# A change to a kernel

A Trainium2 kernel in Tile for eight cores. Each change is traced through the code before it is run; then its result is given, and at the end why.

## The inputs

From the reference program:

~~~python
D_MODEL = 1024
BATCH = 1
SEQ = 512
DEPTH = 2
N_MIXERS = 2
EPS = 1e-6
LRU_WIDTH = 1280
LRU_BLOCKS = 10
LRU_BLOCK_W = LRU_WIDTH // LRU_BLOCKS
LRU_CONV = 4
LRU_C = 8.0
N_HEADS = 16
HEAD_DIM = 64
N_KV = 4
GROUP = N_HEADS // N_KV
N_BRANCH = 3
CMP_BLOCK = 32
CMP_STRIDE = 16
CMP_HIDDEN = 256
SEL_BLOCK = 64
N_SELECT = 8
WINDOW = 512
Q_BLOCK = 64
FORCED_BONUS = 1e4
NEG = -1e30
Q_COLS = N_HEADS * HEAD_DIM
KV_COLS = 2 * N_KV * HEAD_DIM
NSA_IN = Q_COLS + N_BRANCH * KV_COLS + N_BRANCH * N_HEADS
D_FF = 3072
FFN_CONV = 3
kernel_name = "hybrid_rglru_nsa_convffn"
~~~

The reference program's inputs, by name, type and shape, before any split over the cores:

~~~text
x: bfloat16 [1, 512, 1024]
lru_norm_g: bfloat16 [1, 1024]
lru_w_in: bfloat16 [1, 1024, 2560]
lru_conv_w: bfloat16 [1, 4, 1280]
lru_conv_b: bfloat16 [1, 1280]
lru_gate_w: bfloat16 [1, 2, 10, 128, 128]
lru_gate_b: bfloat16 [1, 2, 1280]
lru_a_param: bfloat16 [1, 1280]
lru_w_out: bfloat16 [1, 1280, 1024]
nsa_norm_g: bfloat16 [1, 1024]
nsa_w_in: bfloat16 [1, 1024, 2608]
nsa_cmp_pos: bfloat16 [1, 2, 32, 64]
nsa_cmp_w1: bfloat16 [1, 2, 2048, 256]
nsa_cmp_b1: bfloat16 [1, 2, 256]
nsa_cmp_w2: bfloat16 [1, 2, 256, 64]
nsa_w_out: bfloat16 [1, 1024, 1024]
ffn_norm_g: bfloat16 [2, 1024]
ffn_w_in: bfloat16 [2, 1024, 6144]
ffn_conv_w: bfloat16 [2, 3, 3072]
ffn_conv_b: bfloat16 [2, 3072]
ffn_w_out: bfloat16 [2, 3072, 1024]
final_norm_g: bfloat16 [1024]
~~~

## The kernel

This version passes the check below. Parts that the changes do not touch are left out, as marked.

~~~python
from contextlib import ExitStack
import numpy as np
import ml_dtypes
import concourse.bass as bass
import concourse.tile as tile
from concourse import mybir
BF = mybir.dt.bfloat16
F32 = mybir.dt.float32
A = mybir.AluOpType
AF = mybir.ActivationFunctionType
X = mybir.AxisListType.X
GROUPS = [list(range(8))]
ALLC = ("core_a", "core_b", "hbm")
S = 512
N = 256
# ... lines 16 to 29 left out
def _consts():
    ident = np.eye(128, dtype=np.float32)
# ... lines 32 to 53 left out
    return ident.astype(bf16), cb, kaug, caug, np.ascontiguousarray(qaug.reshape(112, S))
def kernel(tc, ins, outs):
    E = mybir.EngineType
    with tc.manual_schedule(engines={E.PE, E.Activation, E.DVE, E.Pool}):
        _body(tc, ins, outs)
def _body(tc, ins, outs):
    nc = tc.nc
    out = outs[0]
# ... lines 62 to 67 stand in the diff
                        nc.inline_tensor(qaugn, name="qan"))
    es = ExitStack()
    W = es.enter_context(tc.sbuf_pool(name="W", bufs=1))
    R = es.enter_context(tc.sbuf_pool(name="R", bufs=1))
    wk = es.enter_context(tc.sbuf_pool(name="wk", bufs=2))
    ps = es.enter_context(tc.psum_pool(name="ps", bufs=1))
    def MM(shape=(128, N), dt=F32, tag="mm", name="mm"):
        return ps.tile(list(shape), dt, tag=tag, bufs=6 if tag == "mm" else 2, name=name)
    identt = W.tile([128, 128], BF, name="identt")
    cb = W.tile([128, 256], BF, name="cb")
    cf = W.tile([128, 257], F32, name="cf")
    ident = identt[:]
    tri, cmask = cb[:, 0:128], cb[:, 128:256].rearrange("p (q b) -> p q b", q=4)
    identf, onesf, valid = cf[:, 0:128], cf[:, 128:256], cf[:, 256:257]
    lwx = W.tile([128, 8, 256], BF, name="lwx")
    lwy = W.tile([128, 8, 256], BF, name="lwy")
    gw = W.tile([128, 2, 2, 128], BF, name="gw")
# ... lines 85 to 90 stand in the diff
    gcol = W.tile([128, 12], F32, name="gcol")
    fcw = W.tile([128, 2, 4, 3], BF, name="fcw")
    fcwf = W.tile([128, 2, 4, 3], F32, name="fcwf")
    apad = W.tile([128, 3, 2 + S], BF, name="apad")
    ru = [[R.tile([128, 8, N], BF, name=f"ru{c}{b}") for b in range(2)] for c in range(2)]
    rh = [[R.tile([128, 8, N], BF, name=f"rh{s}{c}") for c in range(2)] for s in range(3)]
    rs = [[R.tile([128, 8, 2], F32, name=f"rs{s}{c}") for c in range(2)] for s in range(3)]
    rm = [[R.tile([128, 8, N], BF, name=f"rm{c}{i}") for i in range(3)] for c in range(2)]
    ro = [R.tile([128, 8, N], BF, name=f"ro{c}") for c in range(2)]
# ... lines 100 to 110 stand in the diff
            sy.dma_start(out=dst[:, kk * 4:(kk + 1) * 4, :],
                         in_=lwi[0, kk * 512:(kk + 1) * 512, bass.ds(b0 + off, 256)].rearrange("(k p) c -> p k c", p=128))
    sy.dma_start(out=xt[0][:], in_=x[0, 0:128, :])
    sy.dma_start(out=identt[:], in_=id_d[:, :])
    for t in (1, 2, 3):
        sy.dma_start(out=xt[t][:], in_=x[0, t * 128:(t + 1) * 128, :])
    load_lw(lwx, 1280)
    grow = lp.tile([12, 128], BF, name="grow")
# ... lines 119 to 126 stand in the diff
    gp.dma_start(out=grow[10:11], in_=ins["nsa_norm_g"][0:1])
    for g in range(2):
        sy.dma_start(out=gw[:, g], in_=ins["lru_gate_w"][0, g, bass.ds((pid % 5) * 2, 2)].rearrange("b c d -> c b d"))
    load_lw(lwy, 0)
    xo = lp.tile([128, 4, 128], BF, name="xo")
    sy.dma_start(out=xo[:], in_=x[0, :, bass.ds(pid * 128, 128)].rearrange("(t p) c -> p t c", p=128))
    sy.dma_start(out=lwo[:], in_=ins["lru_w_out"][0].rearrange("(b p) d -> p b d", p=128))
    def ffn_loads(l):
        res = []
        for kk in range(4):
            for h in range(2):
                dst = fwi[l][h][:, kk * 2:(kk + 1) * 2, :]
                res.append((dst, ins["ffn_w_in"][l, kk * 256:(kk + 1) * 256, bass.ds(pid * 384 + 3072 * h, 384)].rearrange(
                    "(k p) c -> p k c", p=128), dst[0:1, 0, 0:1]))
        for hh in range(4):
            dst = fwo[l][:, hh * 2:hh * 2 + 2]
            res.append((dst.rearrange("p r i d -> p r (i d)"),
                        ins["ffn_w_out"][l, hh * 768:(hh + 1) * 768].rearrange("(r p i) d -> p r (i d)", p=128, i=3),
                        dst[0:1, 0, 0, 0:1]))
        return res
    for dst, src, _ in ffn_loads(0):
        sy.dma_start(out=dst, in_=src)
    for l in range(2):
# ... lines 150 to 155 stand in the diff
    def ag(dst, src, pat="R p f -> S p R f"):
        cc = state["cc"]
        sem = cc.sems[state["i"]]
        state["i"] += 1
        inc = cc.remote_dma_broadcast_einops(dst, src, remote_sem=sem, repeat=pat)
        cc.wait_inc(sem, inc, acquire=[dst])
    sc.preload_act_table_set("natural_log_exp_and_others")
    warm = lp.tile([128, 512], BF, name="warm")
    ve.memset(warm[:], 0.0)
    pw = MM([128, 512], name="pw")
    for _ in range(6):
        pe.matmul(pw[:], warm[:, 0:128], warm[:], start=True, stop=True)
    ve.memset(onesf, 1.0)
    ve.memset(valid, 1.0)
    ve.memset(valid[0:31], 0.0)
    ve.memset(mhalf[:], -0.5)
    ve.memset(oner[:], 1.0)
    ve.memset(onesb[:], 1.0 / 1024)
    xpad = lp.tile([128, 2, 3 + S], BF, name="xpad")
    ve.memset(xpad[:, :, 0:3], 0.0)
    ve.memset(apad[:, :, 0:2], 0.0)
    hs = lp.tile([128, 2, S], F32, name="hs")
    us = [W.tile([128, 2, N], BF, name=f"us{c}") for c in range(2)]
    xT = [lx.tile([128, 8, N], BF, name=f"xT{c}") for c in range(2)]
    pcol = lp.tile([128, 2, 5], F32, name="pcol")
    sp = lp.tile([128, 2, 3], F32, name="sp")
    cdiag = lp.tile([128, 2, 4, 128], BF, name="cdiag")
    def gain_cols():
        pg = MM([128, 12], BF, tag="aux", name="pg")
        pe.transpose(pg[:, 0:8], grow[0:8, :], ident[0:8, 0:8])
        ve.tensor_copy(gcol[:, 0:8], pg[:, 0:8])
    def gain_cols2():
        pg = MM([128, 12], BF, tag="aux", name="pg")
        pe.transpose(pg[:, 0:11], grow[0:11, :], ident[0:11, 0:11])
        ve.tensor_copy(gcol[:, 8:11], pg[:, 8:11])
    def lru_cols():
        pp = MM([128, 2, 6], BF, tag="aux", name="pp")
        for b in range(2):
            pe.transpose(pp[:, b, 0:5], prow[0:5, b * 128:(b + 1) * 128], ident[0:5, 0:5])
        ve.tensor_copy(pcol[:], pp[:, :, 0:5])
        ap_ = pcol[:, :, 4]
# ... lines 197 to 208 stand in the diff
        pts = [MM([128, 4, N], BF, name="ptx") for _ in range(2)]
        for t in range(2):
            for d in range(8):
                pe.transpose(pts[d // 4][:, d % 4, t * 128:(t + 1) * 128], xt[2 * c + t][:, d * 128:(d + 1) * 128], ident)
        return pts
    def x_ev(c, pts):
        for d in range(4):
# ... lines 216 to 225 stand in the diff
    def diag_bc(rc):
        dgs = []
        for t in range(2):
            dg = wk.tile([128, 128], F32, name="dg", bufs=4)
            ve.tensor_scalar(dg[:], identf, rc[:, t:t + 1], None, A.mult)
            dgs.append(dg)
        return dgs
    def mm_bc(dgs):
        pb = MM(tag="aux", name="pb")
        for t in range(2):
            pe.matmul(pb[:, t * 128:(t + 1) * 128], onesf, dgs[t][:], start=True, stop=True)
        rb = wk.tile([128, N], F32, name="rb")
        sc.activation(rb[:], pb[:], AF.Copy)
        return rb
    def proj(w, c, b):
        p = MM(name="plx")
        for k in range(8):
            pe.matmul(p[:], w[:, k, b * 128:(b + 1) * 128], xT[c][:, k, :], start=(k == 0), stop=(k == 7))
        return p
    xc = [[lp.tile([128, N], BF, name=f"xc{c}{b}") for b in range(2)] for c in range(2)]
    tg = [lp.tile([128, 2, 2, N], F32, name=f"tg{c}") for c in range(2)]
    av = [lp.tile([128, 2, N], F32, name=f"av{c}") for c in range(2)]
    vv = [lp.tile([128, 2, N], F32, name=f"vv{c}") for c in range(2)]
    bx = [lp.tile([128, 2, N], BF, name=f"bx{c}") for c in range(2)]
    yb = [lp.tile([128, 2, N], BF, name=f"yb{c}") for c in range(2)]
    def x_evac(c, pxs, rb):
        o = c * N
        for b in range(2):
            ve.tensor_tensor(xpad[:, b, 3 + o:3 + o + N], pxs[b][:], rb[:], A.mult)
    def conv_b(c, b):
        o = c * N
        pc = MM(name="pc")
        for k in range(4):
            pe.matmul(pc[:], cdiag[:, b, k, :], xpad[:, b, o + k:o + k + N], start=(k == 0), stop=False)
        pe.matmul(pc[:], brow[0:1, 2, b * 128:(b + 1) * 128], oner[:], start=False, stop=True)
        sc.activation(xc[c][b][:], pc[:], AF.Copy)
    LLt = [lp.tile([128, 2, N], F32, name=f"LL{c}") for c in range(2)]
    def gate_b(c, b):
        pgt = MM([128, 2, N], name="pgt")
        for g in range(2):
            pe.matmul(pgt[:, g, :], gw[:, g, b, :], xc[c][b][:], start=True, stop=False)
            pe.matmul(pgt[:, g, :], brow[0:1, g, b * 128:(b + 1) * 128], oner[:], start=False, stop=True)
        sc.activation(tg[c][:, b], pgt[:], AF.Tanh, scale=0.5)
        ve.tensor_scalar(LLt[c][:, b], tg[c][:, b, 0, :], 1.0, sp[:, b, 2:3], A.add, A.mult)
    def gates2(c):
        a2 = vv[c]
        th = lp.tile([128, 2, N], F32, name="th", bufs=1)
        sc.activation(a2[:], LLt[c][:], AF.Exp, scale=2.0)
        sc.activation(th[:], LLt[c][:], AF.Tanh, scale=-1.0)
        sc.activation(av[c][:], LLt[c][:], AF.Exp)
        for b in range(2):
            ve.scalar_tensor_tensor(bx[c][:, b], tg[c][:, b, 1, :], 1.0, xc[c][b][:], A.add, A.mult)
        ve.scalar_tensor_tensor(vv[c][:], a2[:], 1.0, th[:], A.add, A.mult)
    def y_evac(c, pys, rb):
# ... lines 280 to 364 stand in the diff
        o = c * N
        bt = mus[c]
        ve.tensor_tensor(bt[:], mus[c][:], bx[c][:], A.mult)
# ... lines 368 to 382 stand in the diff
    KT = [late.tile([71, S], BF, name=f"KT{h_}") for h_ in range(2)]
    KC = late.tile([71, 32], BF, name="KC")
    C2 = [late.tile([128, 16 + S], BF, name=f"C2{kv}") for kv in range(2)]
    b1c = late.tile([128, 4], F32, name="b1c")
    V = late.tile([128, 4, 2, 65], BF, name="V")
    gts = late.tile([128, 4, 6], F32, name="gts")
    hbc = late.tile([128, 4, 1], F32, name="hbc")
    HID = late.tile([128, 4, 32], BF, name="HID")
# ... lines 391 to 406 stand in the diff
            sy.dma_start(out=KT[h_][64:71, :], in_=ka_d[7 * h_:7 * h_ + 7, :])
        sy.dma_start(out=KC[64:71, :], in_=ca_d[:, :])
        for kv in range(2):
            sy.dma_start(out=posr[:, kv], in_=ins["nsa_cmp_pos"][0, kv].rearrange("(j i) d -> i j d", j=2))
        sy.dma_start(out=b1r[:], in_=ins["nsa_cmp_b1"][0].rearrange("k (t c) -> (k t) c", c=128))
        sy.dma_start(out=gfb[:], in_=ins["final_norm_g"].rearrange("(o c) -> o c", o=1).to_broadcast([128, 128]))
    def post_h(pout, hprev, hnew, c, st, gi):
        o = c * N
        ve.tensor_tensor(hnew[:, o:o + N], pout[:], hprev[:, o:o + N], A.add)
        hg = wk.tile([128, N], BF, name="hg")
        ve.tensor_scalar(hg[:], hnew[:, o:o + N], gcol[:, gi:gi + 1], None, A.mult)
        ag(rh[st][c][:], hg[:])
        sq = wk.tile([128, N], BF, name="sq")
        sc.activation(sq[:], hnew[:, o:o + N], AF.Square)
        return sq
    def send_ss(sq, c, st):
        pss = MM([128, 2], tag="aux", name="pss")
        for t in range(2):
            pe.matmul(pss[:, t:t + 1], sq[:, t * 128:(t + 1) * 128], onesb[:], start=True, stop=True)
        sss = wk.tile([128, 2], F32, name="sss")
        ve.tensor_scalar(sss[:], pss[:], EPS / 8, None, A.add)
        ag(rs[st][c][:], sss[:])
    def rstd_col(st, c):
        s1 = wk.tile([128, 2], F32, name="s1")
        ve.tensor_reduce(s1[:], rs[st][c][:].rearrange("p r t -> p t r"), X, A.add)
        rc = wk.tile([128, 2], F32, name="rc")
        gp.tensor_tensor(rc[:], s1[:], mhalf[:], A.pow)
        return rc
    def two_chunks(outp, hprev, hnew, st, gi, steps):
        pa = MM(name="po")
        outp[0](pa, 0, outp[1])
        sqa = post_h(pa, hprev, hnew, 0, st, gi)
        load(2)
        pb_ = MM(name="po")
        outp[2](pb_, 0, outp[1] // 2)
# ... lines 442 to 449 stand in the diff
        steps(sqb, rca, dga)
    def lru_out(c):
        def f(p, lo, hi):
            order = [(r, b) for b in range(2) for r in range(5)]
            for n in range(lo, hi):
                r, b = order[n]
# ... lines 456 to 463 left out
    def nsa_out(c):
        def f(p, lo, hi):
            for r in range(lo, hi):
                pe.matmul(p[:], nwo[:, r, :], ro[c][:, r, :], start=(r == 0), stop=(r == 7))
        return f
    def ffn_stage(l, st, hooks, loads=0):
# ... lines 470 to 475 left out
        for c in range(2):
            o = c * N
            src = rh[st][c]
            def mm(hf, i):
                p = MM(name="pf")
# ... lines 481 to 483 left out
            def conv_g(i, p):
# ... lines 485 to 491 left out
                gl = wk.tile([128, N], BF, name="gl", bufs=3)
                sc.activation(gl[:], cv[:], AF.Gelu_apprx_tanh)
                return gl
            def fin(i, p, gl):
                bb = wk.tile([128, N], BF, name="bb")
                ve.tensor_tensor(bb[:], p[:], rb[c][:], A.mult)
                m = wk.tile([128, N], BF, name="m", bufs=4)
                ve.tensor_tensor(m[:], gl[:], bb[:], A.mult)
                ag(rm[c][i][:], m[:])
                load(loads)
# ... lines 502 to 515 left out
            H(c, 4)
            b_2 = mm(1, 2)
            fin(2, b_2, g2)
            H(c, 5)
    def ffn_first(l, st):
        def steps(sqb, rca, dga):
# ... lines 522 to 530 stand in the diff
    fwo[1] = W.tile([128, 8, 3, 128], BF, name="fwo")
    def cmp_prep():
        pb1 = MM([128, 36], BF, tag="aux", name="pb1")
        pe.transpose(pb1[:, 32:36], b1r[:], ident[0:4, 0:4])
        for kv in range(2):
            pe.transpose(pb1[:, kv * 16:kv * 16 + 16], posr[:, kv].rearrange("i j d -> i (j d)"), ident[0:16, 0:16])
# ... lines 537 to 542 stand in the diff
    def p_q(c, rb):
        o = c * N
        pq = MM(name="pq")
        for k in range(8):
            pe.matmul(pq[:], wq[:, k, :], rh[1][c][:, k, :], start=(k == 0), stop=(k == 7))
        return pq
    def e_q(c, pq, rb):
        o = c * N
        for h_ in range(2):
            ve.scalar_tensor_tensor(QT[h_][0:64, o:o + N], pq[64 * h_:64 * h_ + 64, :], 0.125,
                                    rb[64 * h_:64 * h_ + 64, :], A.mult, A.mult)
    def p_k(c, w):
        pk = MM(name="pk")
        for k in range(8):
            pe.matmul(pk[:], w[:, k].rearrange("p b d -> p (b d)"), rh[1][c][:, k, :], start=(k == 0), stop=(k == 7))
        return pk
    def e_k(c, pk, rb):
        o = c * N
        for h_ in range(2):
            ve.tensor_tensor(KT[h_][0:64, o:o + N], pk[64 * h_:64 * h_ + 64, :], rb[64 * h_:64 * h_ + 64, :], A.mult)
    def e_kv0(c, p0, rb):
        o = c * N
        for kv in range(2):
            sl = slice(64 * kv, 64 * kv + 64)
            ve.tensor_tensor(C2[kv][0:64, 16 + o:16 + o + N], p0[sl, :], rb[sl, :], A.mult)
            lo = 16 if c == 0 else 0
            sc.activation(C2[kv][64:128, o + lo:o + N], C2[kv][0:64, o + lo + 16:o + N + 16], AF.Copy)
    def p_v(c, rc):
        for t in range(2):
            qt = 2 * c + t
            pv = MM([128, 134], name="pv")
            for k in range(8):
                pe.matmul(pv[:], rh[1][c][:, k, t * 128:(t + 1) * 128], wv12[:, k, :], start=(k == 0), stop=(k == 7))
            sc.activation(V[:, qt, :, 0:64], pv[:, 0:128].rearrange("p (b d) -> p b d", b=2), AF.Identity,
                          scale=rc[:, t:t + 1])
# ... lines 578 to 583 stand in the diff
    def cmp_mm(c):
        pc = MM([128, 4, 16], tag="aux", name="pcm")
        for kv in range(2):
            for t in range(2):
                for i in range(16):
                    pe.matmul(pc[:, kv * 2 + t, :], w1[kv][:, i, t * 128:(t + 1) * 128],
                              C2[kv][:, 256 * c + i:256 * c + i + 241:16], start=(i == 0), stop=(i == 15),
                              skip_group_check=True)
        return pc
    def cmp_act(c, pc):
        nn, nb0 = (15, 0) if c == 0 else (16, 15)
        if c == 0:
            ve.tensor_tensor(hbc[:, :, 0], pc[:, :, 0], b1c[:], A.add)
        z = wk.tile([128, 4, 16], F32, name="cz")
        z2 = wk.tile([128, 4, 16], F32, name="cz2")
        zz, y = z[:, :, 0:nn], z2[:, :, 0:nn]
        ve.tensor_tensor(zz, pc[:, :, 16 - nn:16], hbc[:].to_broadcast([128, 4, nn]), A.add)
        ve.tensor_tensor(y, zz, zz, A.mult)
        ve.tensor_scalar(y, y, 0.044715, 1.0, A.mult, A.add)
        ve.tensor_tensor(y, y, zz, A.mult)
        sc.activation(y, y, AF.Tanh, scale=0.7978845608028654)
        ve.scalar_tensor_tensor(HID[:, :, nb0:nb0 + nn], y, 1.0, zz, A.add, A.mult)
    def cmp_fin(c):
        nn, nb0 = (15, 0) if c == 0 else (16, 15)
        pkc = MM([64, 32], tag="aux", name="pkc")
        for t in range(2):
            pe.matmul(pkc[:, 0:nn], w2[:, 0, t, :], HID[:, t, nb0:nb0 + nn], start=(t == 0), stop=(t == 1))
        ve.tensor_scalar(KC[0:64, nb0:nb0 + nn], pkc[:, 0:nn], 0.5, None, A.mult)
        nv = nb0 + nn
        pvc = MM([32, 64], tag="aux", name="pvc")
# ... lines 614 to 626 left out
        for br in range(2):
# ... lines 628 to 635 left out
    def u_Sc(qt, hs_=(0, 1)):
        q0, nb = qt * 128, 8 * qt + 7
        scm = MM([128, 2, 32], tag="aux", name="scm")
        for h_ in hs_:
            pe.matmul(scm[:, h_, 0:nb], QT[h_][:, q0:q0 + 128], KC[:, 0:nb], start=True, stop=False, skip_group_check=True)
            pe.matmul(scm[:, h_, 0:nb], ident, cmask[:, qt, 0:nb], start=False, stop=True, skip_group_check=True)
        for h_ in hs_:
            ve.tensor_reduce(units[qt, h_][:, 2:3], scm[:, h_, 0:nb], X, A.max, negate=True)
    def u_M(qt, h_):
        mn = units[qt, h_]
        pm = MM([3, 128], BF, tag="aux", name="pm")
        pe.transpose(pm[:], mn[:], ident)
        sc.activation(QT[h_][64:67, qt * 128:(qt + 1) * 128], pm[:], AF.Copy)
    def u_T(qt, h_):
# ... lines 650 to 657 left out
            tiles = [MM([128, qt + 1, 128], name="st")[:] for _ in range(2)]
        for br in range(2):
# ... lines 660 to 673 left out
    def u_V(qt, h_):
        pT, pC = units[qt, h_]
        nb = 8 * qt + 7
        if h_ == 0:
            pos_[qt] = MM([128, 2, 3, 65], name="po4", tag="mm")
        po = pos_[qt]
        pe.matmul(po[:, h_, 0, :], pC[0:nb, :], VC[qt // 2][0:nb, :], start=True, stop=True, skip_group_check=True)
        for br in range(2):
            for j in range(qt + 1):
                pe.matmul(po[:, h_, 1 + br, :], pT[:, br, j, :], V[:, j, br, :], start=(j == 0), stop=(j == qt),
                          skip_group_check=True)
    def u_comb(qt):
        po = pos_[qt]
        scl = late.tile([128, 2, 3, 1], F32, name="scl", bufs=2)
        ve.reciprocal(scl[:, :, :, 0], po[:, :, :, 64])
        ve.tensor_tensor(scl[:, :, :, 0], scl[:, :, :, 0], gts[:, qt, :].rearrange("p (b h) -> p h b", b=3), A.mult)
        tm = late.tile([128, 2, 3, 64], F32, name="tm", bufs=2)
        ve.tensor_tensor(tm[:], po[:, :, :, 0:64], scl[:].to_broadcast([128, 2, 3, 64]), A.mult)
        oc = late.tile([128, 2, 64], BF, name="oc", bufs=2)
        with nc.allow_low_precision(reason="a sum of three terms, rounded once to bf16"):
            ve.tensor_reduce(oc[:], tm[:].rearrange("p h b d -> p h d b"), X, A.add)
        units["o", qt] = oc
    def u_o(qt):
        pot = MM([128, 128], BF, tag="aux", name="pot")
        pe.transpose(pot[:], units["o", qt][:].rearrange("p h d -> p (h d)"), ident)
        sc.activation(osend[qt // 2][:, (qt % 2) * 128:(qt % 2) * 128 + 128], pot[:], AF.Copy)
    h3 = wk.tile([128, S], F32, name="h")
    nsa = {}
    def nsa_steps(sqb, rca, dga):
        sc.preload_act_table_set("exp_and_others")
        pq = p_q(0, None)
        send_ss(sqb, 1, 1)
        pk = p_k(0, wk12)
        rba = mm_bc(dga)
# ... lines 708 to 789 stand in the diff
    cmp_prep()
    two_chunks((ffn_out(0, 0), 24, ffn_out(0, 1)), h1, h2, 1, 10, nsa_steps)
    h3n = late.tile([128, 4, 128], F32, name="h3n")
    def second_collective():
        cc1.close()
        sh = [t[:] for s in rm for t in s] + [t[:] for s in ru for t in s]
        state["cc"] = es.enter_context(tc.collective(replica_groups=GROUPS, shared_outs=sh, sems=10))
        state["i"] = 0
    def out_b():
        p = MM(name="po")
        nsa_out(1)(p, 0, 8)
        nsa["sq"] = post_h(p, h2, h3, 1, 2, 9)
    def ss_b():
        send_ss(nsa["sq"], 1, 2)
        second_collective()
    def rs_b():
# ... lines 806 to 812 stand in the diff
        pe.transpose(pn[:], h3[:, t * 128:(t + 1) * 128], identf)
# ... lines 814 to 825 stand in the diff
        sa = late.tile([128, 1], F32, name="sa", bufs=2)
        sc.activation(sq[:], hf[:], AF.Square, scale=1.0 / 32, accum_out=sa[:])
        msg = late.tile([128, 65], F32, name="msg", bufs=4)
        ve.tensor_tensor(msg[:].bitcast(BF)[:, 0:128], hf[:], gfb[:], A.mult)
        ve.tensor_scalar(msg[:, 64:65], sa[:], EPS / 8, None, A.add)
        ag(rfin(t)[:].bitcast(F32)[:, :, 0:65], msg[:])
    def fin_recv(t):
        s1 = late.tile([128, 1], F32, name="s1f", bufs=2)
        ve.tensor_reduce(s1[:], rfin(t)[:].bitcast(F32)[:, :, 64], X, A.add)
        rc = late.tile([128, 1], F32, name="rcf", bufs=2)
        gp.tensor_tensor(rc[:], s1[:], mhalf[:, 0:1], A.pow)
# ... lines 837 to 848 stand in the diff
~~~

## The check

Each version is built for the chip and then run in the instruction-level simulator with its race detector on. The run must end, and the outputs must be finite and agree with the reference within bounds. A version can fail by a data race, a semaphore race, a deadlock, NaN or inf, wrong values, a read of memory that it has not written, or a refusal by the build. The simulator fills memory that was never written with NaN and refuses most reads of bytes that still belong to an earlier tile. Tile gives a tile its slot at its first write; tiles of one tag take their slots in the order in which the code first writes them, while other ready work may be reordered; a deadlock over slots is found when the kernel is built. The race detector takes semaphore waits and drains, with what follows from them, as order. Queue order serves between TensorE's matmuls and transposes, except in the row-tile case below; on another engine it does not order a compute instruction's write after an earlier compute instruction's read, whatever the distance. It also counts as data races, when nothing orders them, two engines on one PSUM bank and 32-partition quadrant, reads included; two matmuls from different row tiles of one tiling mode into one bank and quadrant; and two Pool instructions in which different Q7 cores both read or both write the same 16 partitions, the cores being counted from each operand's start partition. A wait on an engine's compute instruction covers its earlier compute instructions. Most reads of SBUF or PSUM bytes last written under another tensor's name are refused, padding included.

## Change 1, to the kernel above

~~~diff
--- before.py
+++ after.py
@@ -62,6 +62,7 @@
     pe, ve, sc, gp, sy = nc.tensor, nc.vector, nc.scalar, nc.gpsimd, nc.sync
     pid = sy.partition_id()
     pidp = gp.partition_id()
+    pida = sc.partition_id()
     idn, cbn, kaugn, caugn, qaugn = _consts()
     id_d, cb_d = nc.inline_tensor(idn, name="idn"), nc.inline_tensor(cbn, name="cbn")
     ka_d, ca_d, qa_d = (nc.inline_tensor(kaugn, name="kan"), nc.inline_tensor(caugn, name="can"),
@@ -85,6 +86,14 @@
     lwo = W.tile([128, 10, 128], BF, name="lwo")
     fwi = [[W.tile([128, 8, 384], BF, name=f"fwi{h}") for h in range(2)], None]
     fwo = [W.tile([128, 8, 3, 128], BF, name="fwo"), None]
+    wq = W.tile([128, 8, 128], BF, name="wq")
+    wk12 = W.tile([128, 8, 2, 64], BF, name="wk12")
+    wkv0 = W.tile([128, 8, 2, 64], BF, name="wkv0")
+    wv12 = W.tile([128, 8, 134], BF, name="wv12")
+    wg48 = W.tile([128, 8, 48], BF, name="wg48")
+    nwo = W.tile([128, 8, 128], BF, name="nwo")
+    w1 = [W.tile([128, 16, 256], BF, name=f"w1{kv}") for kv in range(2)]
+    w2 = W.tile([128, 2, 2, 64], BF, name="w2")
     onesb = W.tile([128, 1], BF, name="onesb")
     oner = W.tile([1, N], BF, name="oner")
     mhalf = W.tile([128, 2], F32, name="mhalf")
@@ -100,11 +109,11 @@
     x = ins["x"]
     L = es.enter_context(ExitStack())
     lp = L.enter_context(tc.sbuf_pool(name="lp", bufs=1))
-    LX = es.enter_context(ExitStack())
-    lx = LX.enter_context(tc.sbuf_pool(name="lx", bufs=1, side="right"))
+    lx = lp
     xt = [lx.tile([128, 1024], BF, name=f"xt{t}") for t in range(4)]
     b0 = (pid % 5) * 256
     b0p = (pidp % 5) * 256
+    b0a = (pida % 5) * 256
     lwi = ins["lru_w_in"]
     def load_lw(dst, off):
         for kk in range(2):
@@ -119,8 +128,8 @@
     prow = lp.tile([5, 256], BF, name="prow")
     brow = lp.tile([1, 3, 256], BF, name="brow")
     sc.dma_start(out=grow[0:8], in_=ins["lru_norm_g"][0].rearrange("(k c) -> k c", k=8))
-    gp.dma_start(out=prow[0:4], in_=ins["lru_conv_w"][0, :, bass.ds(b0p, 256)])
-    gp.dma_start(out=prow[4:5], in_=ins["lru_a_param"][0:1, bass.ds(b0p, 256)])
+    sc.dma_start(out=prow[4:5], in_=ins["lru_a_param"][0:1, bass.ds(b0a, 256)])
+    sc.dma_start(out=prow[0:4], in_=ins["lru_conv_w"][0, :, bass.ds(b0a, 256)])
     gp.dma_start(out=brow[:, 0:2, :], in_=ins["lru_gate_b"][0:1, :, bass.ds(b0p, 256)])
     gp.dma_start(out=brow[:, 2, :], in_=ins["lru_conv_b"][0:1, bass.ds(b0p, 256)])
     gp.dma_start(out=grow[8:10], in_=ins["ffn_norm_g"][:, :])
@@ -150,6 +159,36 @@
         sy.dma_start(out=fcw[:, l, 0:3, :], in_=ins["ffn_conv_w"][l].rearrange("k (p i) -> p k i", i=3))
         sy.dma_start(out=fcw[:, l, 3, :], in_=ins["ffn_conv_b"][l].rearrange("(p i) -> p i", i=3))
     sy.dma_start(out=cb[:], in_=cb_d[:, :])
+    nwr = ins["nsa_w_in"][0].rearrange("(k p) c -> p k c", p=128)
+    g64 = (pid // 2) * 64
+    pend = []
+    def later(dst, src, mark):
+        pend.append((dst, src, mark))
+    def load(n=1):
+        for _ in range(n):
+            if pend:
+                dst, src, mark = pend.pop(0)
+                gp.memset(mark, 0.0)
+                sy.dma_start(out=dst, in_=src)
+    for kk in range(2):
+        later(wq[:, 4 * kk:4 * kk + 4], nwr[:, 4 * kk:4 * kk + 4, bass.ds(pid * 128, 128)], wq[0:1, 4 * kk, 0:1])
+    later(wg48[:], nwr[:, :, 2560:2608], wg48[0:1, 0, 0:1])
+    for br in (1, 2, 0):
+        for kv in range(2):
+            off = 1024 + 512 * br + 256 * kv
+            dst = wkv0[:, :, kv, :] if br == 0 else (wk12[:, :, br - 1, :] if kv == 0 else
+                                                    wv12[:, :, (br - 1) * 64:br * 64])
+            later(dst, nwr[:, :, bass.ds(g64 + off, 64)], dst[0:1, 0, 0:1])
+    for kv in range(2):
+        later(w2[:, kv], ins["nsa_cmp_w2"][0, kv].rearrange("(t p) d -> p t d", p=128), w2[0:1, kv, 0, 0:1])
+        for j in range(2):
+            for ih in range(2):
+                dst = w1[kv][64 * j:64 * j + 64, 8 * ih:8 * ih + 8]
+                later(dst, ins["nsa_cmp_w1"][0, kv, 1024 * j + 512 * ih:1024 * j + 512 * ih + 512].rearrange(
+                    "(i d) h -> d i h", d=64), dst[0:1, 0, 0:1])
+    for r in range(2):
+        dst = nwo[:, 4 * r:4 * r + 4]
+        later(dst, ins["nsa_w_out"][0, 512 * r:512 * r + 512].rearrange("(k p) d -> p k d", p=128), dst[0:1, 0, 0:1])
     shared = [t[:] for s in ru for t in s] + [t[:] for s in rh for t in s] + [t[:] for s in rs for t in s] + \
              [t[:] for s in rm for t in s] + [t[:] for t in ro]
     state = {"i": 0}
@@ -197,12 +236,15 @@
         ve.scalar_tensor_tensor(sp[:, :, 0], ap_, -1.0, ap_, A.mult, A.max)
         sc.activation(sp[:, :, 1], sp[:, :, 0], AF.Exp, scale=-1.0)
         sc.activation(sp[:, :, 1], sp[:, :, 1], AF.Ln, bias=1.0)
+        for k in range(4):
+            gp.tensor_scalar(cdiag[:, 1, k, :], ident, pcol[:, 1, k:k + 1], None, A.mult)
+    def lru_cols2():
+        ap_ = pcol[:, :, 4]
         ve.tensor_scalar(sp[:, :, 0], ap_, -1.0, 0.0, A.mult, A.max)
         ve.tensor_tensor(sp[:, :, 2], sp[:, :, 0], sp[:, :, 1], A.add)
         ve.tensor_scalar(sp[:, :, 2], sp[:, :, 2], -4.0, None, A.mult)
-        for b in range(2):
-            for k in range(4):
-                (gp if b else ve).tensor_scalar(cdiag[:, b, k, :], ident, pcol[:, b, k:k + 1], None, A.mult)
+        for k in range(4):
+            ve.tensor_scalar(cdiag[:, 0, k, :], ident, pcol[:, 0, k:k + 1], None, A.mult)
     ssx = [lp.tile([128, 2], F32, name=f"ssx{c}") for c in range(2)]
     rcx = [lp.tile([128, 2], F32, name=f"rcx{c}") for c in range(2)]
     def x_tr(c):
@@ -216,10 +258,8 @@
             sc.activation(xT[c][:, d, :], pts[0][:, d, :], AF.Identity, scale=gcol[:, d:d + 1])
             ve.tensor_scalar(xT[c][:, 4 + d, :], pts[1][:, d, :], gcol[:, 4 + d:5 + d], None, A.mult)
     def x_ss(c):
-        sq = lp.tile([128, 1024], BF, name="sq0", tag="sqj", bufs=2)
-        sc.activation(sq[:], xt[2 * c][:], AF.Square, scale=1.0 / 32, accum_out=ssx[c][:, 0:1])
-        sq1 = lp.tile([128, 1024], BF, name="sq1", tag="sqj", bufs=2)
-        ve.scalar_tensor_tensor(sq1[:], xt[2 * c + 1][:], 1.0 / 1024, xt[2 * c + 1][:], A.mult, A.mult,
+        sc.activation(av[0][:].bitcast(BF).rearrange("p b n -> p (b n)"), xt[2 * c][:], AF.Square, scale=1.0 / 32, accum_out=ssx[c][:, 0:1])
+        ve.scalar_tensor_tensor(av[1][:].bitcast(BF).rearrange("p b n -> p (b n)"), xt[2 * c + 1][:], 1.0 / 1024, xt[2 * c + 1][:], A.mult, A.mult,
                                 accum_out=ssx[c][:, 1:2])
         ve.tensor_scalar(ssx[c][:], ssx[c][:], EPS, None, A.add)
         gp.tensor_tensor(rcx[c][:], ssx[c][:], mhalf[:], A.pow)
@@ -280,85 +320,63 @@
         for b in range(2):
             ve.tensor_tensor(yb[c][:, b], pys[b][:], rb[:], A.mult)
     ve.tensor_copy(identf, ident)
-    x_ss(0)
     pts = x_tr(0)
     gain_cols()
+    lru_cols()
+    sc.preload_act_table_set("exp_and_others")
+    x_ss(0)
     ptsb = x_tr(1)
     x_ev(0, pts)
     dga = diag_bc(rcx[0])
-    lru_cols()
-    x_ev(1, ptsb)
     pxs = [proj(lwx, 0, 0)]
     rba = mm_bc(dga)
     pxs.append(proj(lwx, 0, 1))
+    x_ev(1, ptsb)
+    lru_cols2()
     x_evac(0, pxs, rba)
     x_ss(1)
-    sc.preload_act_table_set("exp_and_others")
     conv_b(0, 0)
     pxs = [proj(lwx, 1, 0)]
     conv_b(0, 1)
     gate_b(0, 0)
-    dgb = diag_bc(rcx[1])
     pxs.append(proj(lwx, 1, 1))
     gate_b(0, 1)
+    dgb = diag_bc(rcx[1])
     rbb = mm_bc(dgb)
     x_evac(1, pxs, rbb)
-    pys = [proj(lwy, 0, 0)]
+    pys = [proj(lwy, 0, b) for b in range(2)]
     conv_b(1, 0)
+    y_evac(0, pys, rba)
     conv_b(1, 1)
     gates2(0)
-    pys.append(proj(lwy, 0, 1))
+    yg = lp.tile([128, 2, N], BF, name="yg")
+    gp.tensor_tensor(yg[:], yb[0][:], yb[0][:], A.mult)
+    gp.tensor_scalar(yg[:], yg[:], 0.044715, 1.0, A.mult, A.add)
+    gp.tensor_tensor(yg[:], yg[:], yb[0][:], A.mult)
     gate_b(1, 0)
     gate_b(1, 1)
     pys2 = [proj(lwy, 1, b) for b in range(2)]
-    y_evac(0, pys, rba)
     h = wk.tile([128, S], F32, name="h")
     ph = MM([128, 4, 128], BF, tag="aux", name="ph")
     for t in range(4):
         pe.transpose(ph[:, t, :], xo[:, t, :], ident)
     gates2(1)
+    gyA = lp.tile([128, 2, N], BF, name="gy", bufs=2)
+    sc.activation(yg[:], yg[:], AF.Tanh, scale=0.7978845608028654)
     sc.preload_act_table_set("sqrt_and_others")
+    ve.scalar_tensor_tensor(gyA[:], yg[:], 1.0, yb[0][:], A.add, A.mult)
     y_evac(1, pys2, rbb)
     gain_cols2()
-    LX.close()
-    nw = es.enter_context(tc.sbuf_pool(name="nw", bufs=1, side="right"))
-    wq = nw.tile([128, 8, 128], BF, name="wq")
-    wk12 = nw.tile([128, 8, 2, 64], BF, name="wk12")
-    wkv0 = nw.tile([128, 8, 2, 64], BF, name="wkv0")
-    wv12 = nw.tile([128, 8, 134], BF, name="wv12")
-    nwo = nw.tile([128, 8, 128], BF, name="nwo")
-    nwr = ins["nsa_w_in"][0].rearrange("(k p) c -> p k c", p=128)
-    g64 = (pid // 2) * 64
-    pend = []
-    def later(dst, src, mark):
-        pend.append((dst, src, mark))
-    def load(n=1):
-        for _ in range(n):
-            if pend:
-                dst, src, mark = pend.pop(0)
-                ve.memset(mark, 0.0)
-                sy.dma_start(out=dst, in_=src)
-    later(wq[:], nwr[:, :, bass.ds(pid * 128, 128)], wq[0:1, 0, 0:1])
-    for br in (1, 2, 0):
-        for kv in range(2):
-            off = 1024 + 512 * br + 256 * kv
-            dst = wkv0[:, :, kv, :] if br == 0 else (wk12[:, :, br - 1, :] if kv == 0 else
-                                                    wv12[:, :, (br - 1) * 64:br * 64])
-            later(dst, nwr[:, :, bass.ds(g64 + off, 64)], dst[0:1, 0, 0:1])
-    for br in range(3):
-        dst = wv12[:, :, 128 + 2 * br:130 + 2 * br]
-        later(dst, nwr[:, :, bass.ds(pid * 2 + 2560 + 16 * br, 2)], dst[0:1, 0, 0:1])
     mus = []
     for c in range(2):
         mu = vv[c]
-        sc.activation(mu[:], vv[c][:], AF.Sqrt, scale=0.25)
+        sc.activation(mu[:], vv[c][:], AF.Sqrt, scale=0.0625)
         mus.append(mu)
     sc.preload_act_table_set("gelu_apprx_tanh_and_others")
-    gys = []
-    for c in range(2):
-        gy = lp.tile([128, 2, N], BF, name="gy", bufs=2)
-        sc.activation(gy[:], yb[c][:], AF.Gelu_apprx_tanh)
-        gys.append(gy)
+    gyB = lp.tile([128, 2, N], BF, name="gy", bufs=2)
+    sc.activation(gyB[:], yb[1][:], AF.Gelu_apprx_tanh)
+    gys = [gyA, gyB]
+    load(2)
     cc1 = es.enter_context(ExitStack())
     state["cc"] = cc1.enter_context(tc.collective(replica_groups=GROUPS, shared_outs=shared, sems=len(shared)))
     for c in range(2):
@@ -368,15 +386,16 @@
         for b in range(2):
             ve.tensor_tensor_scan(hs[:, b, o:o + N], av[c][:, b], bt[:, b],
                                   0.0 if c == 0 else hs[:, b, o - 1:o], A.mult, A.add)
-            ve.tensor_tensor(us[c][:, b, :], hs[:, b, o:o + N], gys[c][:, b], A.mult)
+            if c == 0:
+                ve.tensor_tensor(us[c][:, b, :], hs[:, b, o:o + N], gys[c][:, b], A.mult)
+            else:
+                ve.scalar_tensor_tensor(us[c][:, b, :], hs[:, b, o:o + N], 2.0, gys[c][:, b], A.mult, A.mult)
             ag(ru[c][b][:], us[c][:, b, :])
-    load(2)
+    load(1)
     ve.tensor_copy(fcwf[:], fcw[:])
     ve.tensor_copy(h[:].rearrange("p (t c) -> p t c", t=4), ph[:])
     L.close()
     late = es.enter_context(tc.sbuf_pool(name="late", bufs=1))
-    w1 = [late.tile([128, 16, 256], BF, name=f"w1{kv}") for kv in range(2)]
-    w2 = late.tile([128, 2, 2, 64], BF, name="w2")
     posr = late.tile([16, 2, 2, 64], BF, name="posr")
     b1r = late.tile([4, 128], BF, name="b1r")
     QT = [late.tile([71, S], BF, name=f"QT{h_}") for h_ in range(2)]
@@ -391,16 +410,6 @@
     VC = [late.tile([32, 65], BF, name=f"VC{c}") for c in range(2)]
     osend = [late.tile([128, N], BF, name=f"osend{c}") for c in range(2)]
     gfb = late.tile([128, 128], BF, name="gfb")
-    for kv in range(2):
-        for j in range(2):
-            for ih in range(2):
-                dst = w1[kv][64 * j:64 * j + 64, 8 * ih:8 * ih + 8]
-                later(dst, ins["nsa_cmp_w1"][0, kv, 1024 * j + 512 * ih:1024 * j + 512 * ih + 512].rearrange(
-                    "(i d) h -> d i h", d=64), dst[0:1, 0, 0:1])
-        later(w2[:, kv], ins["nsa_cmp_w2"][0, kv].rearrange("(t p) d -> p t d", p=128), w2[0:1, kv, 0, 0:1])
-    for r in range(2):
-        dst = nwo[:, 4 * r:4 * r + 4]
-        later(dst, ins["nsa_w_out"][0, 512 * r:512 * r + 512].rearrange("(k p) d -> p k d", p=128), dst[0:1, 0, 0:1])
     def late_smalls():
         for h_ in range(2):
             sy.dma_start(out=QT[h_][64:71, :], in_=qa_d[bass.ds(pid * 14 + 7 * h_, 7), :])
@@ -442,8 +451,6 @@
         send_ss(sqa, 0, st)
         outp[2](pb_, outp[1] // 2, outp[1])
         sqb = post_h(pb_, hprev, hnew, 1, st, gi)
-        if st == 0:
-            late_smalls()
         load(2)
         rca = rstd_col(st, 0)
         dga = diag_bc(rca)
@@ -522,9 +529,10 @@
             box = {}
             def rsb():
                 box["dg"] = diag_bc(rstd_col(st, 1))
-            ffn_stage(l, st, {(0, 0): [lambda: send_ss(sqb, 1, st)], (0, 1): [lambda: mm_bc(dga)], (0, 3): [rsb],
+            ffn_stage(l, st, {(0, 0): [lambda: send_ss(sqb, 1, st)], (0, 1): [lambda: mm_bc(dga), rsb],
                               (1, 0): [lambda: mm_bc(box["dg"])]}, loads=2)
         return steps
+    late_smalls()
     h1 = wk.tile([128, S], F32, name="h")
     two_chunks((lru_out(0), 10, lru_out(1)), h, h1, 0, 8, ffn_first(0, 0))
     fwi[1] = [W.tile([128, 8, 384], BF, name=f"fwi{h_}") for h_ in range(2)]
@@ -537,6 +545,8 @@
         ve.tensor_copy(b1c[:], pb1[:, 32:36])
         for kv in range(2):
             ve.tensor_copy(C2[kv][:, 0:16], pb1[:, kv * 16:kv * 16 + 16])
+        for br in range(3):
+            gp.tensor_copy(wv12[:, :, 128 + 2 * br:130 + 2 * br], wg48[:, :, bass.ds(pidp * 2 + 16 * br, 2)])
         gp.memset(V[:, :, :, 64:65], 1.0)
         for c in range(2):
             gp.memset(VC[c][:, 64:65], 1.0)
@@ -578,6 +588,8 @@
             sc.activation(gts[:, qt, :], pv[:, 128:134], AF.Identity, scale=rc[:, t:t + 1])
         g = gts[:, 2 * c:2 * c + 2, :]
         sc.activation(g, g, AF.Tanh, scale=0.5)
+    def gate_fin(c):
+        g = gts[:, 2 * c:2 * c + 2, :]
         ve.tensor_scalar(g, g, 0.5, 0.5, A.mult, A.add)
         if c == 0:
             ve.tensor_scalar(gts[:, 0, 0:2], gts[:, 0, 0:2], valid, None, A.mult)
@@ -708,82 +720,84 @@
         e_q(0, pq, rba)
         p0 = p_k(0, wkv0)
         e_k(0, pk, rba)
+        p_v(0, rca)
         e_kv0(0, p0, rba)
-        p_v(0, rca)
-        pend.extend(ffn_loads(1))
         u_S(0, 0)
         u_S(0, 1)
+        nsa["rcb"] = rstd_col(1, 1)
+        dgb = diag_bc(nsa["rcb"])
+        pend.extend(ffn_loads(1))
+        pq = p_q(1, None)
         pc = cmp_mm(0)
-        rcb = rstd_col(1, 1)
+        rbb = mm_bc(dgb)
         cmp_act(0, pc)
-        dgb = diag_bc(rcb)
+        e_q(1, pq, rbb)
+        pk = p_k(1, wk12)
         u_S(1, 0)
         u_S(1, 1)
-        rbb = mm_bc(dgb)
-        pq = p_q(1, None)
         cmp_fin(0)
+        e_k(1, pk, rbb)
         u_Sc(0)
+        p0 = p_k(1, wkv0)
         u_Sc(1)
-        pk = p_k(1, wk12)
         load(2)
         u_M(0, 0)
         u_M(0, 1)
+        e_kv0(1, p0, rbb)
+        u_T(0, 0)
         u_M(1, 0)
+        u_T(0, 1)
         u_M(1, 1)
-        e_q(1, pq, rbb)
-        u_T(0, 0)
-        u_T(0, 1)
         load(2)
-        p0 = p_k(1, wkv0)
-        e_k(1, pk, rbb)
+        p_v(1, nsa["rcb"])
         u_T(1, 0)
-        u_T(1, 1)
-        e_kv0(1, p0, rbb)
-        load(2)
         u_V(0, 0)
         u_V(0, 1)
+        gate_fin(0)
         u_comb(0)
-        p_v(1, rcb)
+        u_T(1, 1)
+        pc = cmp_mm(1)
         u_V(1, 0)
         u_V(1, 1)
         u_comb(1)
+        u_o(0)
         u_S(2, 0)
-        pc = cmp_mm(1)
-        u_o(0)
+        cmp_act(1, pc)
         u_o(1)
         ag(ro[0][:], osend[0][:])
-        cmp_act(1, pc)
+        load(2)
         u_S(2, 1)
+        gate_fin(1)
         cmp_fin(1)
         u_Sc(2)
-        load(2)
         u_M(2, 0)
         u_M(2, 1)
         u_S(3, 0)
+        u_Sc(3, (0,))
         u_T(2, 0)
-        u_Sc(3, (0,))
+        u_M(3, 0)
         load(2)
-        u_M(3, 0)
         u_T(2, 1)
         u_V(2, 0)
         u_S(3, 1)
         u_Sc(3, (1,))
-        load(2)
         u_T(3, 0)
         u_V(2, 1)
         u_comb(2)
         u_M(3, 1)
+        pa = MM(name="po")
+        nsa_out(0)(pa, 0, 8)
         u_T(3, 1)
+        sqa = post_h(pa, h2, h3, 0, 2, 9)
         u_o(2)
         u_V(3, 0)
-        pa = MM(name="po")
-        nsa_out(0)(pa, 0, 8)
+        send_ss(sqa, 0, 2)
+        load(2)
         u_V(3, 1)
         u_comb(3)
-        sqa = post_h(pa, h2, h3, 0, 2, 9)
         u_o(3)
         ag(ro[1][:], osend[1][:])
-        send_ss(sqa, 0, 2)
+        load(2)
         rca3 = rstd_col(2, 0)
         nsa["dg"] = diag_bc(rca3)
     h2 = wk.tile([128, S], F32, name="h")
@@ -806,7 +820,7 @@
         nsa["dgb"] = diag_bc(rstd_col(2, 1))
     load(99)
     sc.preload_act_table_set("gelu_apprx_tanh_and_others")
-    ffn_stage(1, 2, {(0, 0): [lambda: mm_bc(nsa["dg"])], (0, 1): [out_b], (0, 2): [ss_b], (0, 4): [rs_b],
+    ffn_stage(1, 2, {(0, 0): [lambda: mm_bc(nsa["dg"])], (0, 1): [out_b], (0, 2): [ss_b], (0, 3): [rs_b],
                      (1, 0): [lambda: mm_bc(nsa["dgb"])]})
     for t in range(4):
         pn = MM([128, 128], tag="aux", name="pn")
@@ -814,12 +828,14 @@
         sc.activation(h3n[:, t, :], pn[:], AF.Copy)
     def rfin(t):
         return ru[t // 2][t % 2]
-    def fin_send(t):
+    def fin_mm(t):
         c, o = t // 2, (t % 2) * 128
         po = MM([128, 128], name="pof")
         for n in range(24):
             i, r = n // 8, n % 8
             pe.matmul(po[:], rm[c][i][:, r, o:o + 128], fwo[1][:, r, i, :], start=(n == 0), stop=(n == 23))
+        return po
+    def fin_send(t, po):
         hf = late.tile([128, 128], F32, name="hf", bufs=2)
         ve.tensor_tensor(hf[:], po[:], h3n[:, t, :], A.add)
         sq = late.tile([128, 128], F32, name="sqf", bufs=2)
@@ -837,12 +853,11 @@
         ob = late.tile([128, 8, 128], BF, name="ob", bufs=2)
         ve.tensor_scalar(ob[:], rfin(t)[:, :, 0:128], rc[:], None, A.mult)
         sy.dma_start(out=out[0, t * 128:(t + 1) * 128, :], in_=ob[:].rearrange("p r c -> p (r c)"))
-    fin_send(0)
-    fin_send(1)
-    fin_send(2)
+    for t in range(3):
+        fin_send(t, fin_mm(t))
+    po = fin_mm(3)
     fin_recv(0)
-    fin_send(3)
-    fin_recv(1)
-    fin_recv(2)
-    fin_recv(3)
+    fin_send(3, po)
+    for t in range(1, 4):
+        fin_recv(t)
     es.close()
~~~

### Trace

1. Hunks in order.
 - `pida` is new on Activation. Nine weight tiles (`wq`, `wk12`, `wkv0`, `wv12`, `wg48`, `nwo`, two of `w1`, `w2`) join pool `W`.
 - `lx = lp`. The `prow` loads move to `sc` with `b0a`.
 - `later`/`load` move up, and `ve.memset(mark...)` becomes `gp.memset`. `pend` is rebuilt with `wg48`.
 - `lru_cols` splits. `x_ss` dumps its squares into `av` instead of tag `sqj`.
 - The LRU block is reordered: `yg` on Pool, `gyA` by tanh, square root scale 0.0625, and factor 2.0 for `c == 1`.
 - `late_smalls` and `rsb` move. `cmp_prep` copies gate columns from `wg48`.
 - `gate_fin` splits off `p_v`. `nsa_steps` is reordered. `fin_send` splits into `fin_mm` and `fin_send`.

2. Space. In bytes per partition, `W` is about 65,984: `w1` 16,384, `fwi` 12,288, `lwx`+`lwy` 8,192, `fwo` 6,144 and the rest. `R` is 18 × 4,096 + 384 = 74,112. `lp` is about 60,928, with `xt` and `xT` 16,384 and `yg` 1,024. From `wk`, the tiles first written before `L.close()` are one `h`, two `rb` and four `dg`: 6,144. That gives 207,168, against 224 − 16 = about 208 KiB. Reserving every printed `wk` tag up front adds about 9,920 and gives 217,088. The left-out lines may declare more `wk` tiles, and the point at which the builder reserves those slots is not printed, so no refusal can be concluded. It stays a risk.

3. `prow`. Both DMAs fill partitions 0-3 and 4 of one tile before `lru_cols` transposes `prow[0:5]`. The offset `(pida % 5) * 256` equals the old one. Nothing breaks.

4. Is `av` junk ever read? `av[0][:].bitcast(BF)` holds 2 × 512 = 1,024 elements, matching `xt`. `sc.activation(av[c][:], LLt[c][:], AF.Exp)` overwrites all 512 floats before the scan reads them, under the same name.

5. Split softplus. `lru_cols` makes `sp[:, :, 1]`; `lru_cols2` rewrites column 0 and makes column 2 before `gate_b(0, 0)` reads `sp[:, b, 2:3]`. `cdiag[:, 0]` is written before `conv_b(0, 0)`, and `cdiag[:, 1]` before `conv_b(0, 1)`.

6. Tag `mm`, six slots. First writes run `pw`, `pts` ×2, `ptsb` ×2, px00 (sixth), px01 (seventh, into `pw`'s slot), pc (eighth, `pts[0]`, freed by `x_ev(0)`), px10, pc, pgt (tenth and eleventh, `ptsb`, freed by `x_ev(1)`), px11, pgt, then `pys` as fourteenth and fifteenth. Even if the fifteenth has to wait for px10's slot, that is freed by `x_evac(1, pxs, rbb)`, whose `mm_bc(dgb)` stands earlier on TensorE. No cycle. On `aux`, `ph` holds one slot until the `h` copy, and `pg` takes the slot of the already copied-out `pb`.

7. Scaling. Square root with 0.0625 halves `mu`, so `hs` is halved in both chunks, the carried initial value included. For `c == 0`, `gyA` = (tanh + 1)·y is twice the GELU; for `c == 1` the factor 2.0 restores it. Both give hs·gelu. `yg` rounds to bf16, a small error.

8. `yg` on Pool. Three in-place operations, all with start partition 0, keep each core on its own 16 partitions. The operands lie in SBUF, which Pool may use.

9. Load counts. `pend` holds 2 + 1 + 6 + 10 + 2 = 21 entries. Entries 0-2 go out before `L.close()`, four more in the first `two_chunks`, and twelve in six `fin` calls, making 19. The last two, `nwo`, go out in the second `two_chunks`. So `wg48` (entry 2) is loaded before `cmp_prep` reads it, and all of `wv12`'s 134 columns are written before `p_v`. The twelve entries of `ffn_loads(1)` meet six `load(2)` calls plus `load(99)`.

10. The marks now on Pool. For `j == 1`, `dst = w1[kv][64 * j:64 * j + 64, ...]`, so `dst[0:1, 0, 0:1]` lies on partition 64. With cores counted from the operand's start partition, core 0 writes the group 64-79. These are entries 12, 13, 17 and 18. An ordinary Pool operation from partition 0 over 128 partitions writes 64-79 by core 4. Does a wait part the two kinds?

11. The last `fin` does `ag(rm[c][i][:], m[:])`, then `load(2)`, issuing entries 17 and 18, both on partition 64. In issue order `cmp_prep` follows with `gp.tensor_copy(wv12[:, :, 128 + 2 * br:130 + 2 * br], wg48[...])` over all 128 partitions. Its inputs come from the `wg48` DMA, entry 2, finished long before; its output columns 128-133 were touched by no earlier entry. The `w1` marks share no byte with either tile, so shared bytes give no reason to wait on entry 18. The DMA of entry 18 waits for the mark, but Pool does not wait for that DMA.

12. Issue order does not close it. The Trainium skill's GPSIMD page states that consecutive Pool instructions are not a barrier between Q7 cores. The mark by core 0 and the copy by core 4 both write the group 64-79, and the detector counts that pair as a data race when nothing orders the two. The pow in `rsb` before entry 12 is a second candidate; it may be ordered if Pool issues the broadcast and waits on DVE, which is not printed. In the earlier text the marks were on DVE, where no such core split exists.

13. The rest. `gate_fin(0)` precedes `u_comb(0)`, and `gate_fin(1)` precedes `u_comb(2)`. `p_v(1, ...)` precedes `u_V(2, 0)`, the first unit reading its rows of `V`. `cmp_fin(0)` precedes `u_Sc(0)`. `cmp_mm(1)` follows `e_kv0(1, ...)`. In `fin_mm(3)`, `po` takes one of six slots, and `fin_recv(0)` uses none. `rs_b` at (0, 3) still follows `ss_b` at (0, 2).

14. Weighing. Arithmetic, load coverage and slots hold. Space is tight but cannot be decided from the printed lines. The suspected fault is the Pool mark on partition 64 followed by a 128-partition Pool copy, if nothing orders the two. The forecast is a data race report in the simulator, with a space refusal as the lesser risk.

Verdict before the run: it fails with a data race (chance of passing: 36 in 100).

### Result

The version was refused by the build.

~~~text
ValueError: Not enough space for pool "lp" with 59.5 kb per partition, max_allocated=0 in MemoryType.SB. There was 54.34375 kb per partition left
Pool allocated at kernel.py:128
~~~

## Trying a fix

The message says that pool `lp` asks for 59.5 kb per partition while 54.34375 kb are left, so 5.15625 KiB (5,280 bytes) are missing. Step 2 computed `lp` at 60,928 bytes, the same 59.5 kb, but left the refusal open. The change puts 28,000 bytes of weight tiles into `W`, 16,384 of them in the line `w1 = [W.tile(...)]`, while `lx = lp` adds `xt` and `xT` to `lp`. A repair must free 5,280 bytes while `lp` lives. `w1` suits: its first load is entry 10, and only entries 0 to 2 go out before `L.close()`, so `late` can hold it. Its marks on partition 64, named in steps 10 to 12, sit beside 128-partition Pool copies; they need DVE, as before.

~~~diff
--- before.py
+++ after.py
@@ -93,5 +93,4 @@
     wg48 = W.tile([128, 8, 48], BF, name="wg48")
     nwo = W.tile([128, 8, 128], BF, name="nwo")
-    w1 = [W.tile([128, 16, 256], BF, name=f"w1{kv}") for kv in range(2)]
     w2 = W.tile([128, 2, 2, 64], BF, name="w2")
     onesb = W.tile([128, 1], BF, name="onesb")
@@ -163,11 +162,11 @@
     g64 = (pid // 2) * 64
     pend = []
-    def later(dst, src, mark):
-        pend.append((dst, src, mark))
+    def later(dst, src, mark, *eng):
+        pend.append((dst, src, mark, *eng))
     def load(n=1):
         for _ in range(n):
             if pend:
-                dst, src, mark = pend.pop(0)
-                gp.memset(mark, 0.0)
+                dst, src, mark, *eng = pend.pop(0)
+                (eng[0] if eng else gp).memset(mark, 0.0)
                 sy.dma_start(out=dst, in_=src)
     for kk in range(2):
@@ -180,14 +179,4 @@
                                                     wv12[:, :, (br - 1) * 64:br * 64])
             later(dst, nwr[:, :, bass.ds(g64 + off, 64)], dst[0:1, 0, 0:1])
-    for kv in range(2):
-        later(w2[:, kv], ins["nsa_cmp_w2"][0, kv].rearrange("(t p) d -> p t d", p=128), w2[0:1, kv, 0, 0:1])
-        for j in range(2):
-            for ih in range(2):
-                dst = w1[kv][64 * j:64 * j + 64, 8 * ih:8 * ih + 8]
-                later(dst, ins["nsa_cmp_w1"][0, kv, 1024 * j + 512 * ih:1024 * j + 512 * ih + 512].rearrange(
-                    "(i d) h -> d i h", d=64), dst[0:1, 0, 0:1])
-    for r in range(2):
-        dst = nwo[:, 4 * r:4 * r + 4]
-        later(dst, ins["nsa_w_out"][0, 512 * r:512 * r + 512].rearrange("(k p) d -> p k d", p=128), dst[0:1, 0, 0:1])
     shared = [t[:] for s in ru for t in s] + [t[:] for s in rh for t in s] + [t[:] for s in rs for t in s] + \
              [t[:] for s in rm for t in s] + [t[:] for t in ro]
@@ -397,4 +386,15 @@
     L.close()
     late = es.enter_context(tc.sbuf_pool(name="late", bufs=1))
+    w1 = [late.tile([128, 16, 256], BF, name=f"w1{kv}") for kv in range(2)]
+    for kv in range(2):
+        later(w2[:, kv], ins["nsa_cmp_w2"][0, kv].rearrange("(t p) d -> p t d", p=128), w2[0:1, kv, 0, 0:1])
+        for j in range(2):
+            for ih in range(2):
+                dst = w1[kv][64 * j:64 * j + 64, 8 * ih:8 * ih + 8]
+                later(dst, ins["nsa_cmp_w1"][0, kv, 1024 * j + 512 * ih:1024 * j + 512 * ih + 512].rearrange(
+                    "(i d) h -> d i h", d=64), dst[0:1, 0, 0:1], ve)
+    for r in range(2):
+        dst = nwo[:, 4 * r:4 * r + 4]
+        later(dst, ins["nsa_w_out"][0, 512 * r:512 * r + 512].rearrange("(k p) d -> p k d", p=128), dst[0:1, 0, 0:1])
     posr = late.tile([16, 2, 2, 64], BF, name="posr")
     b1r = late.tile([4, 128], BF, name="b1r")
~~~

Moving `w1` leaves 70.34375 KiB for `lp`, which needs 59.5, and `late` gets the same room, with `w1` back in it as in the passing kernel. The 21 entries keep their order. DVE marks remove the pair of Pool cores on partitions 64 to 79. The risk lies in what the refusal hid: the reordered PSUM tags, the Pool copy at a register offset, and left-out `late` tiles. A pass is somewhat more likely than not. Chance of passing: 66 in 100.

The patched version passed the check.

The run confirms that moving `w1` to `late` cures the space refusal; the patched version was not run on a chip. The patch gives up keeping `w1` in `W` and its marks on Pool. "they need DVE, as before" is not proven: no run tried the patch with those marks on Pool, so that hunk may add nothing. Moving one of the two `w1` tiles, 8,192 bytes, would also cover the 5,280.

## Why change 1 failed

A pool must fit whole, all its tags times their slots, in what the open pools leave; the message shows this by refusing `lp` as a unit. Before the change the moved weights, all but the new `wg48`, stood in `nw`, opened after `LX.close()`, and in `late`, opened after `L.close()`. They took up room that `lx` and `lp` had given back. The line `lx = lp` makes `lp` larger but does not raise the total, since `lx` was open beside `lp` before and held the same `xt` and `xT`.

On a chip. The build refuses this version, so no program exists and nothing reaches a chip.

The trace in hindsight. Step 2 went wrong. It computed "gives 217,088", already about 4,200 over the usable size of about 212,800, then dropped the sum because "the point at which the builder reserves those slots is not printed". A slot given at first write does not mean that a pool's region grows with use. The earlier code hinted at this: `LX.close()` stands before `nw` opens, and `L.close()` before `late`, staging that fits pools which hold their whole region while open. `wk` is open until `es.close()`. Left-out `wk` tiles could only raise the total.

Steps 10 to 12 made a Pool race the finding. The build refused the version before any race could be reported, so the forecast of a race report was false. The patched version has the `w1` marks on DVE, so its pass does not show whether that pair would be reported.

Step 14 repeats the error of step 2: "cannot be decided from the printed lines" is false, since the printed tiles alone exceed the usable size. Step 8 also calls all three `yg` operations in-place; the first reads `yb[0]` and writes `yg`, which does not change its conclusion.

To carry over. When a change moves tiles from pools that open after another closes into a pool open throughout, add every open pool at its full size, all tags times slots, at the moment the next pool opens. A lower bound already over the usable size decides for a refusal.
